# A change to a kernel

A Trainium2 kernel in raw Bass. Each change is traced through the code before it is run; then its result is given, and at the end why.

## The inputs

From the reference program:

~~~python
D_MODEL = 1024
BATCH = 1
SEQ = 1024
DEPTH = 1
DEC_BATCH = 8
DEC_SEQ = 1
PAST_LEN = 1024
PAGE_SIZE = 128
N_META = 16
D_RWKV = D_MODEL // 2
RWKV_HEAD = 64
H_RWKV = D_RWKV // RWKV_HEAD
LORA_DECAY = 64
LORA_A = 64
LORA_GATE = 128
D_FOX = D_MODEL // 2
FOX_HEAD = 64
H_FOX = D_FOX // FOX_HEAD
D_FF = 4 * D_MODEL
Q_BLOCK = 128
D_SHIFT = 3 * D_RWKV + LORA_DECAY + LORA_A + LORA_GATE
D_FOX_IN = 3 * D_FOX + H_FOX
D_GATES = 2 * D_MODEL
D_IN = D_SHIFT + D_FOX_IN + D_GATES
RMS_EPS = 1e-6
GN_EPS = 64e-5
kernel_name = 'rwkv7_fox_gated_hybrid_step'
~~~

The reference program's inputs, by name, type and shape:

~~~text
x_prompt: float32 [1, 1024, 1024]
x_sample: float32 [8, 1, 1024]
state_shift: float32 [1, 8, 1792]
state_wkv: float32 [1, 8, 8, 64, 64]
cache_k: float32 [1, 80, 128, 8, 64]
cache_v: float32 [1, 80, 128, 8, 64]
cache_logf: float32 [1, 80, 128, 8]
page_table: int32 [8, 8]
meta_tokens: float32 [16, 1024]
norm_mix: float32 [1, 1024]
w_in: float32 [1, 1024, 5384]
mu_shift: float32 [1, 1792]
w0: float32 [1, 512]
w_decay_up: float32 [1, 64, 512]
a0: float32 [1, 512]
w_a_up: float32 [1, 64, 512]
w_g_up: float32 [1, 128, 512]
k_k: float32 [1, 512]
k_a: float32 [1, 512]
r_k: float32 [1, 8, 64]
ln_x_w: float32 [1, 512]
ln_x_b: float32 [1, 512]
b_forget: float32 [1, 8]
w_br_rwkv: float32 [1, 512, 1024]
w_br_fox: float32 [1, 512, 1024]
w_out: float32 [1, 1024, 1024]
norm_ffn: float32 [1, 1024]
w_ffn_up: float32 [1, 1024, 4096]
w_ffn_down: float32 [1, 4096, 1024]
norm_final: float32 [1024]
~~~

## The kernel

This version passes the check below. Parts that the changes do not touch are left out, as marked.

~~~python
from contextlib import ExitStack
import numpy as np
import concourse.bass as bass
from concourse import mybir
from concourse.alu_op_type import AluOpType as ALU
F32 = mybir.dt.float32
F32R = mybir.dt.float32r
I32 = mybir.dt.int32
ACT = mybir.ActivationFunctionType
AX = mybir.AxisListType
P = 128
D = 1024
KT = D // P
T_META, SEQ, DEC = 16, 1024, 8
TP = T_META + SEQ
TS = TP + DEC
TT = 1050
NG, G = 3, TT // 3
C = 104
NC = TP // C
HD = 64
NH = 8
HP = NH // 2
# ... lines 24 to 33 left out
N_LV = 7
# ... lines 35 to 38 left out
PV_RW, PV_FOX, PV_GATE, PV_BR, PV_OUT, PV_FF = 7, 6, 8, 8, 4, 32
V_FOX0 = PV_RW
V_GATE0 = V_FOX0 + PV_FOX
V_BR0 = V_GATE0 + PV_GATE
V_OUT0 = V_BR0 + PV_BR
V_FF0 = V_OUT0 + PV_OUT
# ... lines 45 to 50 stand in the diff
        self.eng, self.sem, self.base, self.n = eng, sem, 0, 0
    def __call__(self, ins):
# ... lines 53 to 55 left out
    def enter(self, i, per, first=0):
        self.outer, self.per = self.base + self.n, per
        self.base, self.n = i * per + (self.outer - first * per), 0
    def leave(self, count):
        assert self.n == self.per, ("steps in the loop's body", self.n, self.per)
        self.base, self.n = self.outer + count * self.per, 0
class Steps:
    def __init__(self, sem, names):
        self.sem, self.names, self.next = sem, names, 0
# ... lines 65 to 68 left out
    def done(self, ins, name):
        assert self.names[self.next] == name, (self.names[self.next], name)
        self.next = (self.next + 1) % len(self.names)
        ins.then_inc(self.sem, 1)
def build(nc, A):
    with ExitStack() as ctx:
        def sem(name):
            return ctx.enter_context(nc.semaphore(name))
        ctx.enter_context(nc.sbuf_tensor("sb", [P, SB_COLS], F32))
        sb_at = nc.sbuf_base - 4 * SB_COLS
# ... lines 79 to 85 stand in the diff
        ysamp_dram = nc.dram_tensor("ysamp_dram", [DEC, NH, HD], F32, kind="Internal").ap()
        def own(name, at, *dims, dtype=F32):
            assert at + int(np.prod(dims)) <= SB_COLS
            return nc.alloc_sbuf_tensor_at(name, [P, *dims], dtype, offset=sb_at + 4 * at).ap()
        placed = 0
        def keep_tensor(name, *dims):
            nonlocal placed
# ... lines 93 to 101 stand in the diff
        lfT = keep_tensor("log_forget", TT)
        ht_at = placed
        HT = keep_tensor("normed", KT, TT)
        FX = keep_tensor("fox", 12, TT)
        ar = placed
        rw_end = ar + -(-RW_T * TT // 8) * 8
        arena = own("arena", ar, SB_COLS - ar)
        def view(at, *dims):
            n = int(np.prod(dims))
            assert ar <= at and at + n <= SB_COLS, (at, n)
# ... lines 112 to 119 left out
        class Region:
            def __init__(self, at, n):
                self.at, self.end = at, at + n
            def take(self, *dims):
                n = 1
                for d in dims:
                    n *= d
                v = view(self.at, *dims)
                self.at += n
                assert self.at <= self.end, (self.at, self.end)
                return v
# ... lines 131 to 135 left out
        ar_end = SB_COLS - HP * TT - 8 * HP * DEC
# ... lines 137 to 146 left out
        w_in = [sem("w_in0"), sem("w_in1")]
        unit_done = sem("unit_done")
# ... lines 149 to 189 left out
        def pe_unit_split(pe, v, s, x, ready=None, of=BRO, nk=KT):
# ... lines 191 to 202 left out
            last.then_inc(unit_done, 1)
        def act_split(act, v, s, of=BRO):
            act.wait_ge(w_in[s], 16 * (v + 1))
            if not isinstance(v, int) or v > 0:
                act.wait_ge(unit_done, 2 * v + s - 1)
            act.copy(of[0][s][0], W[:, s]).then_inc(w_hi[s], 1)
        def dve_split(dve, v, s, of=BRO):
            dve.wait_ge(w_hi[s], v + (of[1] + 1))
            dve.tensor_tensor(of[0][s][1], W[:, s], of[0][s][0], ALU.subtract).then_inc(w_split[s], 1)
# ... lines 212 to 228 left out
        def act_rms(act, n):
            rstd = norms[n][2]
            for g in range(NG):
                act.wait_ge(ssum_ready[n], g + 1)
                act.activation(rstd[:, g * G:(g + 1) * G], norm_out(n, g), ACT.Ln, scale=1.0 / D,
                               bias=par[:, V_EPS:V_EPS + 1]).then_inc(rms_ready[n], 1)
            act.wait_ge(rms_ready[n], NG)
            act.activation(rstd, rstd, ACT.Exp, scale=-0.5).then_inc(rms_ready[n], 1)
        def dve_add_square(dve, n, k, slot):
# ... lines 238 to 241 left out
            dve.tensor_tensor(sqsum, sqsum, sq[:, slot], ALU.add).then_inc(sq_added, 1)
        def dve_rms(dve, n):
            dve.wait_ge(rms_ready[n], NG + 1)
# ... lines 245 to 247 left out
        def normed0(dve, k):
            h = HT[:, k, :] if isinstance(k, int) else HT[:, bass.ds(k, 1), :].rearrange("p o n -> p (o n)")
# ... lines 250 to 268 stand in the diff
            s, g = divmod(m, NG)
            if g == NG - 1:
                act.wait_ge(unit_done, 2 * v + (s + 1))
            else:
                act.wait_ge(sub_done, 4 * v + (2 * s + g + 1 - 4 * V_FOX0))
            act.copy(dst, PS[:, 6 + m % 2, 0:G]).then_inc(sub_read, 1)
# ... lines 275 to 282 left out
        HN = NC // 2
        N_UN = HP * HN
        SL = NC + 1
# ... lines 286 to 321 left out
        r_att.at = ar + 6 * HP * C
# ... lines 323 to 371 left out
        gt_done, gt_read = sem("gt_done"), sem("gt_read")
# ... lines 373 to 377 left out
        r_top = Region(ar_end - RW_T * (2 * DEC + 1) - TT - 2 * NH, RW_T * (2 * DEC + 1) + TT + 2 * NH)
        wf4 = view(ar_end, KT, 32)
        GT_at = r_top.at - HP * TT
        GT = view(GT_at, HP, TT)
        assert r_rw.at <= GT_at
# ... lines 383 to 390 left out
        prep_stored, bg_stored, bg_in = sem("prep_stored"), sem("bg_stored"), sem("bg_in")
        st_in, g_stored, g_back = sem("st_in"), [sem("g_stored0"), sem("g_stored1")], [sem("g_back0"), sem("g_back1")]
        r_ch = Region(ar, ar_end - ar)
# ... lines 394 to 400 stand in the diff
        HB, HR = 64, C - 64
        Xm, XTr, XTF = r_ch.take(NH, HB), r_ch.take(NH, HB), r_ch.take(NH, C)
        r_c2 = r_ch
        MK = r_c2.take(NH, 2, C)
        MB = r_c2.take(NH, 2, C)
        T1 = r_c2.take(NH, HB)
        Bm = r_c2.take(NH, HB), r_c2.take(NH, HB)
# ... lines 408 to 419 stand in the diff
                      + [f"prod_{m}{i}" for i in range(2) for m in "kb"] + ["z", "x_0", "x_1"]
                      + [f"{t}_{lv}_{q}" for lv in LEVELS for t in (("t1", "t2x", "t2") if lv < N_LV - 1 else ("t1", "t2"))
# ... lines 422 to 433 left out
        ch_pool = Steps(sem("ch_pool"), [f"bm_{lv}_{b}" for lv in range(N_LV - 1) for b in ("top", "low")] + ["bonus", "gate"])
# ... lines 435 to 461 left out
        def _(sp):
            def load_w(v, s, wait=True):
                if wait:
                    sp.wait_ge(unit_done, 2 * v + s - 1)
                sp.dma_start(W[:, s, :], A["wu"][bass.ds(2 * v + s, 1), :, :].rearrange("o p n -> (o p) n")
                             if not isinstance(v, int) else A["wu"][2 * v + s]).then_inc(w_in[s], 16)
# ... lines 468 to 473 left out
            for k in range(KT):
                if k < 2:
                    load_w(0, k, wait=False)
                sp.dma_start(HT[:, k, :], A["xt"][:, k, :]).then_inc(x_in[k], 16)
# ... lines 478 to 483 left out
            def keep_tile(kind, p, src):
                sp.dma_start(chunk_dram[:, kind, p, :], src[:, p, 0:TP]).then_inc(prep_stored, 16)
# ... lines 486 to 505 left out
            def load_chunk(c):
                here = slice(c * C, (c + 1) * C) if isinstance(c, int) else bass.ds(c * C, C)
                sp.dma_start(CH, chunk_dram[:, :, :, here]).then_inc(st_in, 16)
# ... lines 509 to 516 left out
            def load_bg(c):
                sp.wait_ge(ch_pool.sem, ch_pool.before(c))
                here = slice(c * C, (c + 1) * C) if isinstance(c, int) else bass.ds(c * C, C)
                sp.dma_start(BGc, bg_dram[:, :, here]).then_inc(bg_in, 16)
            def sp_chunk(c, gates, more, lf_of):
# ... lines 522 to 526 left out
                if lf_of is not None:
                    load_lf(lf_of)
                for s in range(2):
                    if gates:
                        sp_gate(c - C_FOX, s)
                    load_w(c + (V_FOX0 + 1), s)
            def sp_gate(x, s):
                sp.wait_ge(sub_read, 2 * NG * x + (2 * NG * PV_FOX + NG * s + NG + 2))
                dst = gate_dram[2 * x + s] if isinstance(x, int) else gate_dram[bass.ds(2 * x + s, 1)]\
                    .rearrange("o p n -> (o p) n")
                sp.dma_start(dst, SGs[:, s]).then_inc(g_stored[s], 16)
            sp.wait_ge(prep_stored, 16 * 6 * HP)
# ... lines 539 to 547 stand in the diff
                sp_chunk(c, False, True, c)
            with sp.Fori(C_FOX, DEC) as c:
                sp_chunk(c, True, True, c)
            sp_chunk(NC - 2, True, True, None)
            sp_chunk(NC - 1, True, False, None)
            sp.wait_ge(ch_pe.sem, ch_pe.before(NC))
            sp.wait_ge(ch_dve.sem, ch_dve.before(NC))
# ... lines 555 to 561 left out
            def spread(dst, kind):
                for e in range(2):
                    sp.dma_start(dst[e * HD:(e + 1) * HD].rearrange("p b h k -> p (b h k)"),
                                 samp_dram[kind, e * (DEC // 2):(e + 1) * (DEC // 2), :]
# ... lines 566 to 649 left out
            for g in range(NG):
                for j in range(KT // 2):
                    sp.wait_ge(out_made, KT * g + 2 * j + 2)
                    sp.dma_start(A["o_y"][:, 2 * j:2 * j + 2, g * G:(g + 1) * G],
                                 HT[:, 2 * j:2 * j + 2, g * G:(g + 1) * G]).then_inc(out_stored, 16)
            sp.wait_ge(kv_stored, 16)
            sp.wait_ge(sp_stored, 16)
            sp.wait_ge(out_stored, 16 * (2 + NG * KT // 2))
        @block.tensor
        def _(pe):
            def first_tile(k, s):
# ... lines 661 to 667 left out
                if k == KT - 1:
                    last.then_inc(unit_done, 1)
# ... lines 670 to 708 left out
            pe.wait_ge(ksq_read, NG * HP)
            def gate_low(n0, n1):
                for n in range(n0, n1):
                    p, g = divmod(n, NG)
                    if n >= 2:
                        pe.wait_ge(gt_read, n - 1)
# ... lines 715 to 735 left out
            fill0 = Filler(pe, V_FOX0)
            for p in range(HP):
# ... lines 738 to 740 left out
                for g in range(NG):
                    last = pe.matmul(PS[:, 3 * (p % 2) + g, 0:G], blk, prk[p][:, g * G:(g + 1) * G], start=True,
# ... lines 743 to 746 left out
                else:
                    fill0.run(4)
            pe.sem_inc(ch_pe.sem, 1)
            def y_back(c):
                pe.wait_ge(ch_dve.sem, ch_dve.after(c, "norm"))
                for p in range(HP):
# ... lines 753 to 759 stand in the diff
                    for p in range(HP):
                        last = pe.transpose(PS[0:C, bank, p * P:(p + 1) * P], src[:, p], ident)
                    ch_pe.done(last, name)
                def vcols(h):
                    at = h % HP * P + h // HP * HD
                    return slice(at, at + HD)
                def hrows(h):
                    return slice(h // HP * HD, (h // HP + 1) * HD)
                def by_halves(bank, j, lhs, rhs, h=None):
                    at = slice(j * HB, (j + 1) * HB)
                    a = lhs[:, (bank % 2) * 4 + j]
                    b = rhs if h is None else rhs[:, h]
# ... lines 772 to 818 left out
                for lv in LEVELS[:-1]:
                    for q in range(2):
                        if q == 0:
                            pe.wait_ge(ch_pool.sem, ch_pool.after(c, f"bm_{lv}_low"))
# ... lines 823 to 891 left out
                for h, e, p, rows in by_rows():
                    last = pe.matmul(s_out(rows, p), Bn[0:C, vcols(h)], NU[0:C, h * HD:(h + 1) * HD], start=False,
                                     stop=(p == HP - 1), skip_group_check=True)
                ch_pe.done(last, "s")
                fill.run()
                if c == NC - 1:
                    y_back(c)
            for c in range(NC):
                pe_chunk(c)
            pe.wait_ge(ch_act.sem, ch_act.before(NC))
            for kind in range(6):
                last = pe.transpose(PS[0:HP * DEC, kind // 4, kind % 4 * P:(kind % 4 + 1) * P],
                                    d_col[:, kind].rearrange("p a b -> p (a b)"), ident)
            last.then_inc(ds_pe, 1)
            def pe_v(ts):
                for t in ts:
                    if t >= 2:
                        pe.wait_ge(vt_read, t - 1)
                    for hp in range(HP):
# ... lines 911 to 917 stand in the diff
            pe.wait_ge(ds_dve, 4)
            for p in range(HP):
# ... lines 920 to 922 left out
            Filler(pe, V_BR0 - 1).run()
            pe.wait_ge(vt_read, NC)
            pe.wait_ge(sub_read, 2 + 2 * NG * PV_FILL)
# ... lines 926 to 1148 left out
        def _(act):
# ... lines 1150 to 1170 left out
            for p in range(HP):
                act.wait_ge(ksq_read, NG * (p + 1))
# ... lines 1173 to 1179 left out
            act.copy(g3(f_part), grp(0)).then_inc(f_kept, 1)
            act.wait_ge(mixed, RW_T)
            act.activation(RW[:, 13, :], RW[:, 13, :], ACT.Sigmoid).then_inc(pa, 1)
            def gate_kept(n0, n1):
                for n in range(n0, n1):
                    p, g = divmod(n, NG)
                    act.wait_ge(gt_done, n + 1)
                    if p < HP:
                        act.copy(GT[:, p, g * G:(g + 1) * G], PS[:, 6 + n % 2, 0:G]).then_inc(gt_read, 1)
                    else:
                        act.activation(lfT[0:NH, g * G:(g + 1) * G], PS[0:NH, 6 + n % 2, 0:G], ACT.Identity,
                                       bias=par[0:NH, V_BF:V_BF + 1]).then_inc(gt_read, 1)
# ... lines 1192 to 1199 left out
            gate_kept(2 * HP, NG * HP + NG)
            act.sem_inc(f_read, 1)
            act.wait_ge(gt_read, NG * HP + NG)
            act.sem_inc(sub_read, 2)
            act.wait_ge(bb_made, HP)
            for kind, src in ((1, KK), (2, BB), (3, RW[:, HP:2 * HP]), (5, RW[:, 2 * HP:3 * HP])):
                order(act.copy(d_col[:, kind], src[:, :, TP:TS]))
            order(act.copy(bg_col[:, HP:2 * HP], GT[:, :, TP:TS]))
            order(act.activation(d_col[:, 0], LW[:, :, TP:TS], ACT.Exp, scale=-E_HALF))
            act.sem_inc(d_col_ready, 1)
            act.wait_ge(bon_made, HP)
            order(act.copy(bg_col[:, 0:HP], BON[:, :, TP:TS]))
# ... lines 1212 to 1215 left out
            def gate_out(x, m):
                s, g = divmod(m, NG)
# ... lines 1218 to 1224 stand in the diff
                    else:
                        s, g = divmod(m, NG)
                        act_fill(act, c + V_FOX0, m, FX[:, bass.ds(2 * c + s, 1), g * G:(g + 1) * G]
# ... lines 1228 to 1230 left out
                here = bass.ds(c * C, C)
# ... lines 1232 to 1234 left out
                ch_act.done(act.copy(Vc, CH[:, 2]), "v")
                wait(ch_dve, "scan_3")
                ch_act.done(act.activation(E1, Lc, ACT.Exp, scale=-E_HALF), "e1")
                ch_act.done(act.activation(E3, Lc, ACT.Exp, scale=E_HALF), "e3")
                wait(ch_dve, "lm")
                ch_act.done(act.activation(E2, Lm, ACT.Exp, scale=-E_HALF), "e2")
                out(0)
# ... lines 1242 to 1247 stand in the diff
                    return ap[0:C, 4 * q:4 * q + 4].rearrange("p a b -> p (a b)")
                for q in range(2):
                    wait(ch_pe, f"x_{q}")
                    ch_act.done(act.copy(quad(Xm, q), PS[0:C, q, 0:4 * HB]), f"x_{q}")
                out(2)
                for lv in LEVELS:
                    for q in range(2):
                        wait(ch_pe, f"t1_{lv}_{q}")
                        if lv > 1:
                            wait(ch_pe, f"t2_{lv - 1}_{q}")
                        part = slice(0, C) if lv < N_LV - 1 else low
# ... lines 1259 to 1264 stand in the diff
                out(4)
                wait(ch_dve, "var")
                ch_act.done(act.activation(gst[0:C, 2], gst[0:C, 1], ACT.Ln, scale=1.0 / HD,
                                           bias=par[0:C, V_GEPS:V_GEPS + 1]), "ln")
                wait(ch_act, "ln")
                ch_act.done(act.activation(gst[0:C, 3], gst[0:C, 2], ACT.Exp, scale=-0.5), "rstd")
                out(5)
                act.wait_ge(bg_in, 16 * c + 16)
                wait(ch_pe, "yt")
                for p in range(HP):
# ... lines 1275 to 1284 stand in the diff
                     PS[0:HP * DEC, 0:2, :].rearrange("p a b -> p (a b)")[:, 0:6 * P]).then_inc(ds_act, 1)
# ... lines 1286 to 1291 stand in the diff
                           bias=cst[0:NH, C_ONE:C_ONE + 1]).then_inc(f_read, 1)
            def gate_pair(x):
                for m in range(2 * NG):
                    gate_out(x, m)
                    s, g = divmod(m, NG)
                    if g == NG - 1:
                        act.wait_ge(sub_read, 2 * NG * x + (2 * NG * PV_FOX + NG * s + NG + 2))
                        act.dma_start(gate_dram[2 * x + s] if isinstance(x, int) else
                                      gate_dram[bass.ds(2 * x + s, 1)].rearrange("o p n -> (o p) n"), SGs[:, s])\
                           .then_inc(g_stored[s], 16)
                        v = 2 * x + (2 * (V_GATE0 + 1) + s)
                        act.dma_start(W[:, s, :], A["wu"][v] if isinstance(x, int) else
                                      A["wu"][bass.ds(v, 1), :, :].rearrange("o p n -> (o p) n")).then_inc(w_in[s], 16)
            gate_pair(NC - C_FOX)
            for t in range(NC):
                act.wait_ge(vt_ready, t + 1)
                act.copy(vnat[0:C, t, :], PS[0:C, 3 + t % 2, :]).then_inc(vt_read, 1)
            with act.Fori(NC - C_FOX + 1, PV_GATE - 1) as x:
# ... lines 1310 to 1358 left out
            for k in range(HP):
                act.copy(YS[0][:, k], YT[:, k, :]).then_inc(yh_made, 1)
            act_split(act, V_BR0, 1, of=BRO)
            act.wait_ge(da_step, 11)
            for k in range(HP):
                act.copy(FOXS[0][:, k], FX[:, k, :]).then_inc(fh_made, 1)
# ... lines 1365 to 1429 left out
        def _(dve):
# ... lines 1431 to 1434 left out
            for k in range(KT):
                dve.wait_ge(x_in[k], 16)
                dve.wait_ge(h0_hi, k + 1)
                dve.scalar_tensor_tensor(H0[1][:, k], HT[:, k, :], par[:, V_NM + k:V_NM + k + 1],
                                         H0[0][:, k].bitcast(F32), ALU.mult, ALU.subtract).then_inc(h0_ready, 1)
# ... lines 1440 to 1451 left out
            def mix_pair(i, more, tiles=range(2)):
                for s in tiles:
# ... lines 1454 to 1456 left out
                    dve.wait_ge(unit_done, 2 * i + (s + 1))
# ... lines 1458 to 1466 left out
                    dve.scalar_tensor_tensor(cut(0, TT), mtmp, par[:, bass.ds(2 * i + (V_MU + s), 1)],
                                             cut(0, TT), ALU.mult, ALU.add).then_inc(mixed, 1)
# ... lines 1469 to 1494 left out
            def bonus(p):
                dve.wait_ge(krk_done, p + 1)
                dve.tensor_tensor(g3(BON[:, p]), grp(p % 2), g3(RW[:, 2 * HP + p, :]), ALU.mult).then_inc(bon_made, 1)
            for p in range(HP):
                r_, k_ = RW[:, p, :], RW[:, HP + p, :]
                dve.wait_ge(lora_read, 2 * p + 2)
                order(dve.tensor_scalar(mtmp, BB[:, p], 1.0, par[:, V_KA + p:V_KA + p + 1], ALU.subtract, ALU.mult))
                order(dve.scalar_tensor_tensor(k_, mtmp, 1.0, k_, ALU.add, ALU.mult))
# ... lines 1503 to 1505 left out
            for p in range(HP):
                bonus(p)
# ... lines 1508 to 1514 left out
            order(dve.memset(XTF[low, :, top], 0.0))
            order(dve.tensor_copy(identP[top], ident[top, 0:HB]))
# ... lines 1517 to 1523 stand in the diff
                    ch_dve.done(ins, name)
                    dve.wait_ge(ch_dve.sem, ch_dve.after(c, name))
                dve.wait_ge(ch_pe.sem, ch_pe.before(c))
                dve.wait_ge(st_in, 16 * c + 16)
                for p in range(HP):
                    done(dve.tensor_tensor_scan(Lc[:, p], ones[:, 0:C], CH[:, 3, p], 0.0, ALU.mult, ALU.add),
                         f"scan_{p}")
                done(dve.tensor_tensor(Lm, Lc, CH[:, 3], ALU.subtract), "lm")
                wait(ch_act, "e1")
                done(dve.tensor_tensor(AR[:, :, 1], CH[:, 0], E1, ALU.mult), "r")
                wait(ch_act, "e3")
                done(dve.tensor_tensor(Kc, CH[:, 1], E3, ALU.mult), "k")
                done(dve.tensor_tensor(Bc, CH[:, 5], E3, ALU.mult), "b")
                wait(ch_act, "e2")
                done(dve.tensor_tensor(AR[:, :, 0], CH[:, 4], E2, ALU.mult), "a")
                wait(ch_pe, "nat_b")
# ... lines 1540 to 1545 stand in the diff
                        wait(ch_pe, f"prod_{m}{i}")
                        done(dve.tensor_tensor(
                            dst[0:C].rearrange("p (e a) x t -> p e a (x t)", e=2)[:, :, 2 * i:2 * i + 2],
                            PS[0:C, bank:bank + 2, 0:4 * C].rearrange("p e (a n) -> p e a n", a=2),
                            cm, ALU.mult), f"mask_{m}{i}")
                wait(ch_pool, "bm_0_low")
                done(dve.tensor_tensor(XTr[0:C], identP[0:C].unsqueeze(1).to_broadcast([C, NH, HB]),
                                       Bm[0][0:C], ALU.subtract), "xt_init")
                def quad(ap, q):
                    return ap[0:C, 4 * q:4 * q + 4].rearrange("p a b -> p (a b)")
                for lv in LEVELS:
                    def moved(bank, part, n):
                        return PS[part, bank, 0:4 * HB].rearrange("p (a b) -> p a b", a=4)[:, :, 0:n]
                    if lv < N_LV - 1:
                        part = slice(0, C) if lv < N_LV - 2 else top
                        for q in range(2):
                            wait(ch_pe, f"t2x_{lv}_{q}")
                            done(dve.tensor_tensor(quad(Xm, q)[part], quad(Xm, q)[part], PS[part, 2 + q, 0:4 * HB],
                                                   ALU.subtract), f"x_{lv}_{q}_x")
                    for q in range(2):
                        wait(ch_pe, f"t2_{lv}_{q}")
                        four = slice(4 * q, 4 * q + 4)
                        if lv < N_LV - 2:
                            done(dve.tensor_tensor(quad(XTr, q), quad(XTr, q), PS[0:C, 4 + q, 0:4 * HB],
                                                   ALU.subtract), f"x_{lv}_{q}_xt")
                        elif lv < N_LV - 1:
                            done(dve.tensor_tensor(XTF[top, four, top], XTr[top, four], moved(4 + q, top, HB),
                                                   ALU.subtract), f"x_{lv}_{q}_xt")
                            done(dve.tensor_tensor(XTF[low, four, low], XTr[low, four, 0:HR], moved(4 + q, low, HR),
                                                   ALU.subtract), f"x_{lv}_{q}_xl")
# ... lines 1576 to 1581 stand in the diff
                    return ap.unsqueeze(2).to_broadcast([C, NH, HD])
                def by_head(ap):
                    return ap.rearrange("p (e a v) -> p e a v", e=2, a=HP)
                def spread4(k):
                    return gst[0:C, k].rearrange("p (e a) -> p e a", e=2).unsqueeze(3).to_broadcast([C, 2, HP, HD])
                y = PS[0:C, 2:4, 0:HP * HD].rearrange("p e (a v) -> p e a v", a=HP)
                ych = Yc[0:C].rearrange("p (a e v) -> p e a v", a=HP, e=2)
                wait(ch_pe, "y")
                done(dve.tensor_reduce(gst[0:C, 0].rearrange("p (e a) -> p e a", e=2), y, AX.X, ALU.add), "sum")
                done(dve.tensor_scalar(gst[0:C, 0], gst[0:C, 0], 1.0 / HD, None, ALU.mult), "mean")
                wait(ch_pe, "s")
                done(dve.tensor_tensor(St, St, PS[:, 1, 0:HP * HD].rearrange("p (a b) -> p a b", a=HP),
                                       ALU.add), "state_sum")
                done(dve.tensor_tensor(St, St, E1[:, :, C - 1:C].to_broadcast([P, HP, HD]), ALU.mult), "state")
                done(dve.tensor_tensor(ych, y, spread4(0), ALU.subtract), "center")
                done(dve.tensor_tensor(by_head(Zm[0:C]), ych, ych, ALU.mult), "sq")
                done(dve.tensor_reduce(gst[0:C, 1].rearrange("p (e a) -> p e a", e=2), by_head(Zm[0:C]), AX.X,
# ... lines 1599 to 1604 stand in the diff
            order(dve.memset(f_ones[0:NH], 1.0))
            order(dve.tensor_tensor_scan(f_c[0:NH], f_ones[0:NH], lfT[0:NH, 0:TP], 0.0, ALU.mult, ALU.add))
# ... lines 1607 to 1612 left out
            for e in range(2):
                half = slice(e * HD, (e + 1) * HD)
                for hp in range(HP):
                    for s in range(2):
                        at = (hp * DEC + HP * s) * 32 + 2 * hp + e
                        order(dve.tensor_scalar(flat_q[half, at:at + 3 * 40 + 1:40],
                                                FX[half, hp, TP + HP * s:TP + HP * s + HP], SCALE, None, ALU.mult))
                order(dve.scalar_tensor_tensor(
                    qkd[half].rearrange("p b (a e) -> p a b e", e=2)[:, :, :, e], FX[half, 0:HP, TP:TS], SCALE,
                    FX[half, HP:2 * HP, TP:TS], ALU.mult, ALU.mult))
# ... lines 1623 to 1641 left out
            dve.tensor_tensor(dS, dS, dT, ALU.add).then_inc(ds_dve, 1)
# ... lines 1643 to 1645 left out
            dve.tensor_reduce(dU, dT, AX.X, ALU.add).then_inc(ds_dve, 1)
# ... lines 1647 to 1710 left out
            def dve_decode(u):
                if K_END < u < K_END + 5:
                    dve.wait_ge(pv_done, u - 1)
                if u == K_END:
# ... lines 1715 to 1717 left out
                    dve.tensor_tensor(lft, lft, lfd, ALU.add).then_inc(da_step, 1)
# ... lines 1719 to 1773 left out
            def low_y(k):
                dve.wait_ge(yh_made, k + 1)
                dve.tensor_tensor(YS[1][:, k], YT[:, k, :], YS[0][:, k], ALU.subtract).then_inc(y_split, 1)
# ... lines 1777 to 1794 left out
            for k in range(HP):
                dve.wait_ge(fh_made, k + 1)
                dve.tensor_tensor(FOXS[1][:, k], FX[:, k, :], FOXS[0][:, k], ALU.subtract).then_inc(f_split, 1)
            dve.sem_inc(sg_used, 2)
            with dve.Fori(0, KT) as n:
                for s in range(2):
                    dst = MG[:, bass.ds(n, 1), :].rearrange("p o n -> p (o n)") if s == 0 else gtmp
                    dve.wait_ge(sg_ready, 2 * n + (s + 1))
                    dve.wait_ge(unit_done, 2 * n + (2 * V_BR0 + s + 1))
# ... lines 1804 to 1810 left out
                dve.tensor_tensor(dst, dst, gtmp, ALU.add).then_inc(mg_ready, 1)
                dve_split(dve, n + (V_BR0 + 1), 1, of=BRO)
                dve.wait_ge(mgh_made, n + 1)
                dve.tensor_tensor(MGS[1][:, tile, :].rearrange("p o n -> p (o n)"), dst,
                                  MGS[0][:, tile, :].rearrange("p o n -> p (o n)"), ALU.subtract).then_inc(mg_split, 1)
# ... lines 1816 to 1818 left out
            def residual(j, unit, s):
                dst = g3(XT[:, bass.ds(2 * j + s, 1), :].rearrange("p o n -> p (o n)"))
                dve.wait_ge(unit_done, unit)
                dve.tensor_tensor(dst, dst, grp(s), ALU.add).then_inc(evac[s], 1)
            for k in range(KT):
# ... lines 1824 to 1827 left out
                dve.scalar_tensor_tensor(HS[1][k], XT[:, k, :], par[:, V_NF + k:V_NF + k + 1],
                                         HS[0][:, k].bitcast(F32), ALU.mult, ALU.subtract).then_inc(h_ready, 1)
# ... lines 1830 to 1832 left out
            def dve_up(c):
                with dve.Fori(0, KT // 2) as j:
                    for s in range(2):
                        dve.wait_ge(unit_done, 2 * KT * c + 2 * j + (2 * V_FF0 + s + 1))
# ... lines 1837 to 1841 left out
                        dve.tensor_tensor(FS[1][:, dst].rearrange("p o n -> p (o n)"), RL[s],
                                          FS[0][:, dst].rearrange("p o n -> p (o n)"),
                                          ALU.subtract).then_inc(ff_ready, 1)
# ... lines 1845 to 1863 left out
            def end_add(g):
                part = XT[:, KT - 1, g * G:(g + 1) * G]
                dve.wait_ge(end_done, g + 1)
                dve.tensor_tensor(part, part, PS[:, NG + g, 0:G], ALU.add).then_inc(end_added, 1)
# ... lines 1868 to 1883 left out
        def _(pool):
            pool.sem_inc(ch_pool.sem, 1)
            with pool.Fori(0, NC) as c:
                pool.wait_ge(ch_dve.sem, ch_dve.after(c, "mask_b1"))
                for lv in range(N_LV - 1):
# ... lines 1889 to 1892 left out
                    for part, name in ((top, "top"), (low, "low")):
                        n = part.stop - part.start
                        mask = cst[part, C_LV + lv * C + part.start:C_LV + lv * C + part.stop]
                        ch_pool.done(pool.tensor_tensor(Bm[lv % 2][part, :, 0:n], MB[part, :, 0, part],
                                                        mask.unsqueeze(1).to_broadcast([n, NH, n]), ALU.mult),
                                     f"bm_{lv}_{name}")
                        pool.wait_ge(ch_pool.sem, ch_pool.after(c, f"bm_{lv}_{name}"))
# ... lines 1900 to 1909 stand in the diff
            pool.tensor_tensor(YT[:, :, TP:TS], YT[:, :, TP:TS], bg_col[:, HP:2 * HP], ALU.mult).then_inc(o_done, 1)
            mask = cst[0:C, C_AM:C_AM + C].unsqueeze(1)
            def first_masks(i):
                pool.wait_ge(nc_in[i % 2], 16 * (i // 2 + 1))
                last = (NC - 1) * C
                pool.tensor_tensor(nc8[i % 2][0:C, :, last:], nc8[i % 2][0:C, :, last:],
                                   mask.to_broadcast([C, 2, C]), ALU.add)
                pool.tensor_tensor(nc5[i % 2][0:C].rearrange("p e (b t) -> p (e b) t", t=C),
                                   nc8[i % 2][0:C, :, 0:HN * C], mask.to_broadcast([C, 2 * HN, C]), ALU.add)\
                    .then_inc(nc_masked, 1)
            def next_masks(i, a):
                pool.wait_ge(tt_done, tt_upto[3 * (HN * i + a) + 2])
                down, up = (NC - 2 - a) * C, a * C
                pool.tensor_tensor(nc8[i % 2][0:C, :, down:down + C], nc8[i % 2][0:C, :, down:down + C],
                                   mask.to_broadcast([C, 2, C]), ALU.add)
# ... lines 1925 to 1950 left out
def lay_out(inp):
# ... lines 1952 to 1964 left out
    gates = np.stack([gr, gf], 1).reshape(2 * KT, P, D)
# ... lines 1966 to 1995 left out
    sp = o["o_sp"].reshape(2, HD, HP, HD).transpose(2, 0, 3, 1).reshape(NH, HD, HD)
# ... lines 1997 to 2016 left out
~~~

## The check

Each version is built for the chip and then run in the instruction-level simulator with its race detector on. The run must end, and the outputs must be finite and agree with the reference within bounds. A version can fail by a data race, a semaphore race, a deadlock, NaN or inf, wrong values, a read of memory that it has not written, or a refusal by the build. The simulator fills memory that was never written with NaN and refuses most reads of bytes that still belong to an earlier tile. The race detector takes semaphore waits and drains, with what follows from them, as order. Queue order serves between TensorE's matmuls and transposes, except in the row-tile case below; on another engine it does not order a compute instruction's write after an earlier compute instruction's read, whatever the distance. It also counts as data races, when nothing orders them, two engines on one PSUM bank and 32-partition quadrant, reads included; two matmuls from different row tiles of one tiling mode into one bank and quadrant; and two Pool instructions in which different Q7 cores both read or both write the same 16 partitions, the cores being counted from each operand's start partition. A wait on an engine's compute instruction covers its earlier compute instructions. Most reads of SBUF or PSUM bytes last written under another tensor's name are refused, padding included.

## Change 1, to the kernel above

~~~diff
--- before.py
+++ after.py
@@ -45,6 +45,7 @@
 PAIRS = V_FF0 + PV_FF
 PV_FILL = PV_FOX + PV_GATE
 C_FOX = PV_FOX
+NS = 6
 SB_COLS = 56904
 class Order:
     def __init__(self, eng, sem):
@@ -79,7 +80,7 @@
         PT_SB = ctx.enter_context(nc.sbuf_tensor("page_ids", [1, DEC * NPG], I32))
         PS = ctx.enter_context(nc.psum_tensor("ps", [P, 8, 512], F32))
         chunk_dram = nc.dram_tensor("chunk_dram", [P, 6, HP, TP], F32, kind="Internal").ap()
-        bg_dram = nc.dram_tensor("bg_dram", [P, HP, TP], F32, kind="Internal").ap()
+        bg_dram = nc.dram_tensor("bg_dram", [P, 2 * HP, TP], F32, kind="Internal").ap()
         gate_dram = nc.dram_tensor("gate_dram", [2 * KT, P, TT], F32, kind="Internal").ap()
         cneg_dram = nc.dram_tensor("cneg_dram", [NH, TP], F32, kind="Internal").ap()
         samp_dram = nc.dram_tensor("samp_dram", [6, DEC, NH * HD], F32, kind="Internal").ap()
@@ -93,9 +94,11 @@
             at, placed = placed, placed + -(-int(np.prod(dims)) // 8) * 8
             return own(name, at, *dims)
         cst = keep_tensor("constants", C_ALL)
+        w_at = placed
         W = keep_tensor("weights", 2, D)
         wl_at = placed
         wl = keep_tensor("lora_weights", 512)
+        wg_at = placed
         wg = keep_tensor("gate_weights", 512)
         wf = keep_tensor("forget_weights", KT, NH)
         par = keep_tensor("params", V_ALL)
@@ -250,19 +253,31 @@
             gain = par[:, V_NM + k:V_NM + k + 1] if isinstance(k, int) else par[:, bass.ds(k + V_NM, 1)]
             dve.scalar_tensor_tensor(h, h, gain, norms[0][2], ALU.mult, ALU.mult).then_inc(h_ready, 1)
         class Filler:
-            def __init__(self, pe, v):
-                self.pe, self.v = pe, v
-                self.left = [(s, g, k) for s in range(2) for g in range(NG) for k in range(KT)]
+            def __init__(self, pe, v, ns=0, first=None):
+                self.pe, self.v, self.ns, self.first = pe, v, ns, first
+                late = [*range(NS, KT), *range(NS)] if ns or first else range(KT)
+                self.left = [(s, g, i, k) for s in range(2) for g in range(NG) for i, k in enumerate(late)]
             def run(self, n=None):
-                for s, g, k in self.left[:n]:
+                for s, g, i, k in self.left[:n]:
                     m = NG * s + g
-                    if k == 0:
-                        if g == 0:
+                    at = slice(g * G, (g + 1) * G)
+                    if i == 0:
+                        if g == 0 and self.ns:
+                            self.pe.wait_ge(wf_done[s], self.v - V_FOX0)
+                        elif g == 0:
                             self.pe.wait_ge(w_in[s], 16 * self.v + 16)
                         self.pe.wait_ge(sub_read, 2 * NG * self.v + (m + 1 - 2 * NG * V_FOX0))
-                    last = self.pe.matmul(PS[:, 6 + m % 2, 0:G], W[:, s, k * P:(k + 1) * P],
-                                          HT[:, k, g * G:(g + 1) * G], start=(k == 0), stop=(k == KT - 1))
-                    if k == KT - 1:
+                    if m == 0 and self.first is not None and k < NS:
+                        self.pe.wait_ge(self.first, k + 1)
+                    out, w = PS[:, 6 + m % 2, 0:G], W[:, s, k * P:(k + 1) * P]
+                    if k < self.ns:
+                        wl_ = WL[:, s, k * P:(k + 1) * P]
+                        self.pe.matmul(out, fill_w(s, k), HF[:, k, at], start=False, stop=False)
+                        self.pe.matmul(out, fill_w(s, k), HL[:, k, at], start=False, stop=False)
+                        last = self.pe.matmul(out, wl_, HF[:, k, at], start=False, stop=(i == KT - 1))
+                    else:
+                        last = self.pe.matmul(out, w, HT[:, k, at], start=(i == 0), stop=(i == KT - 1))
+                    if i == KT - 1:
                         last.then_inc(unit_done if g == NG - 1 else sub_done, 1)
                 self.left = self.left[n:] if n is not None else []
         def act_fill(act, v, m, dst):
@@ -394,7 +409,7 @@
         CH = r_ch.take(6, HP, C)
         SGs = r_ch.take(2, TT)
         Lc, Lm = r_ch.take(HP, C), r_ch.take(HP, C)
-        E1, E2, E3 = r_ch.take(HP, C), r_ch.take(HP, C), r_ch.take(HP, C)
+        E1, E2, E3 = r_ch.take(HP, C), Lm, r_ch.take(HP, C)
         AR = r_ch.take(HP, 2, C)
         Kc, Bc, Vc = r_ch.take(HP, C), r_ch.take(HP, C), r_ch.take(HP, C)
         Kn, Bn, Vn = r_ch.take(512), r_ch.take(512), r_ch.take(512)
@@ -408,12 +423,34 @@
         identP = r_c2.take(HB)
         top, low = slice(0, HB), slice(HB, C)
         Zm = r_c2.take(512)
-        NU = r_c2.take(512)
+        NU = T1.rearrange("p a b -> p (a b)")
         St = r_ch.take(HP, HD)
-        Yc = r_c2.take(512)
+        Yc = Xm.rearrange("p a b -> p (a b)")
         gst = r_c2.take(4, NH)
-        BGc = r_ch.take(HP, C)
-        assert r_ch.at <= GT_at
+        BGc = r_ch.take(2 * HP, C)
+        hf_at = -(-r_ch.at // 8) * 8
+        HF = own("fill_high", hf_at, NS, TT, dtype=F32R)
+        HL = own("fill_low", ht_at, KT, TT, dtype=F32R)
+        wf_at = hf_at + NS * TT
+        WF = [[(0, NS, own("w_fill0", wf_at, NS * P, dtype=F32R))],
+              [(0, 4, own("w_fill1a", wg_at, 4 * P, dtype=F32R)),
+               (4, NS, own("w_fill1b", wf_at + NS * P, (NS - 4) * P, dtype=F32R))]]
+        WL = own("w_fill_low", w_at, 2, D, dtype=F32R)
+        assert r_ch.at <= GT_at and wf_at + (2 * NS - 4) * P <= ar_end
+        wf_high, wf_done = [sem("wf_high0"), sem("wf_high1")], [sem("wf_done0"), sem("wf_done1")]
+        hf_made, hl_made, h_restored = sem("hf_made"), sem("hl_made"), sem("h_restored")
+        def fill_w(s, k):
+            return [t[:, (k - k0) * P:(k - k0 + 1) * P] for k0, k1, t in WF[s] if k0 <= k < k1][0]
+        def fill_split_high(act, i, s):
+            act.wait_ge(w_in[s], 16 * i + 16 * (V_FOX0 + 1))
+            for k0, k1, t in WF[s]:
+                last = act.copy(t, W[:, s, k0 * P:k1 * P])
+            last.then_inc(wf_high[s], 1)
+        def fill_split_low(dve, i, s):
+            dve.wait_ge(wf_high[s], i)
+            for k0, k1, t in WF[s]:
+                last = dve.tensor_tensor(WL[:, s, k0 * P:k1 * P], W[:, s, k0 * P:k1 * P], t, ALU.subtract)
+            last.then_inc(wf_done[s], 1)
         bonus_added = sem("bonus_added")
         LEVELS = range(1, N_LV)
         ch_pe = Steps(sem("ch_pe"), ["nat_k", "nat_b", "nat_v"]
@@ -539,9 +576,12 @@
             sp.wait_ge(r_copied, 1)
             load_chunk(0)
             for p in range(HP):
+                sp.wait_ge(gt_read, NG * (p + 1))
+                sp.dma_start(bg_dram[:, HP + p, :], GT[:, p, 0:TP]).then_inc(bg_stored, 16)
+            for p in range(HP):
                 sp.wait_ge(bon_made, p + 1)
                 sp.dma_start(bg_dram[:, p, :], BON[:, p, 0:TP]).then_inc(bg_stored, 16)
-            sp.wait_ge(bg_stored, 16 * HP)
+            sp.wait_ge(bg_stored, 16 * 2 * HP)
             sp.wait_ge(sh_stored, 16)
             sp.wait_ge(ids_in, 16)
             with sp.Fori(0, C_FOX) as c:
@@ -753,7 +793,7 @@
                     last = pe.transpose(PS[:, 0, p * C:(p + 1) * C], Yc[0:C, p * P:(p + 1) * P], ident[0:C, 0:C])
                 ch_pe.done(last, "yt")
             def pe_chunk(c):
-                fill = Filler(pe, c + V_FOX0) if c else fill0
+                fill = Filler(pe, c + V_FOX0, NS, hl_made if c == 1 else None) if c else fill0
                 def wait(steps, name):
                     pe.wait_ge(steps.sem, steps.after(c, name))
                 def natural(src, bank, name):
@@ -911,7 +951,7 @@
                         last = pe.transpose(PS[0:C, 3 + t % 2, hp * P:(hp + 1) * P],
                                             FX[:, 2 * HP + hp, t * C:(t + 1) * C], ident)
                     last.then_inc(vt_ready, 1)
-            Filler(pe, V_GATE0 + (NC - C_FOX)).run()
+            Filler(pe, V_GATE0 + (NC - C_FOX), first=h_restored).run()
             pe_v(range(NC))
             with pe.Fori(V_GATE0 + (NC - C_FOX) + 1, V_BR0 - 1) as v:
                 Filler(pe, v).run()
@@ -1218,7 +1258,7 @@
                 if g == 0:
                     act.wait_ge(g_stored[s], 16 * x + 16)
                 act_fill(act, x + V_GATE0, m, SGs[:, s, g * G:(g + 1) * G])
-            def act_chunk(c, gates):
+            def act_chunk(c, gates, early=True, late=True):
                 def out(m):
                     if gates:
                         gate_out(c - C_FOX, m)
@@ -1242,6 +1282,8 @@
                 out(1)
                 wait(ch_pe, "nat_k")
                 ch_act.done(act.copy(Kn[0:C], PS[0:C, 0, :]), "nat_k")
+                if early:
+                    fill_split_high(act, c, 1)
                 wait(ch_pe, "z")
                 ch_act.done(act.copy(Zm[0:C].rearrange("p (e n) -> p e n", e=2), PS[0:C, 2:4, 0:HP * HD]), "z")
                 def quad(ap, q):
@@ -1259,6 +1301,12 @@
                         ch_act.done(act.copy(quad(T1, q)[part], PS[part, q, 0:4 * HB]), f"t1_{lv}_{q}")
                     if lv == 4:
                         out(3)
+                    if lv == 5 and late:
+                        fill_split_high(act, c + 1, 0)
+                    if not early:
+                        if lv == 1:
+                            act.wait_ge(bg_stored, 16 * 2 * HP)
+                        act.copy(HF[:, lv - 1], HT[:, lv - 1, :]).then_inc(hf_made, 1)
                 wait(ch_pe, "u")
                 ch_act.done(act.mul(NU[0:C].rearrange("p (e n) -> p e n", e=2), PS[0:C, 4:6, 0:HP * HD],
                                     -1.0), "nu")
@@ -1275,10 +1323,12 @@
                     ch_act.done(act.activation(YT[:, p, here], PS[:, 0, p * C:(p + 1) * C], ACT.Identity,
                                                scale=par[:, V_LW + p:V_LW + p + 1],
                                                bias=par[:, V_LB + p:V_LB + p + 1]), f"y_{p}")
-            with act.Fori(0, C_FOX) as c:
+            act_chunk(0, False, early=False)
+            with act.Fori(1, C_FOX) as c:
                 act_chunk(c, False)
-            with act.Fori(C_FOX, NC) as c:
+            with act.Fori(C_FOX, NC - 1) as c:
                 act_chunk(c, True)
+            act_chunk(NC - 1, True, late=False)
             act.wait_ge(ch_pe.sem, ch_pe.before(NC))
             act.wait_ge(ds_pe, 1)
             act.copy(d_nat[0:HP * DEC].rearrange("p k c -> p (k c)"),
@@ -1286,6 +1336,7 @@
             act.wait_ge(sp_stored, 16)
             act.wait_ge(ch_pool.sem, ch_pool.before(NC))
             act.wait_ge(f_read, 1)
+            act.wait_ge(h_restored, NS)
             order(act.activation(f_t[0:NH], lfT[0:NH], ACT.Abs))
             order(act.activation(f_t[0:NH], f_t[0:NH], ACT.Exp, scale=-1.0))
             act.activation(f_t[0:NH], f_t[0:NH], ACT.Ln,
@@ -1517,7 +1568,7 @@
             order(dve.tensor_copy(identP[low], ident[low, HB:2 * HB]))
             order(dve.memset(YT[:, :, TS:TT], 0.0))
             dve.sem_inc(ch_dve.sem, 1)
-            with dve.Fori(0, NC) as c:
+            def dve_chunk(c, early=True, late=True):
                 def wait(steps, name):
                     dve.wait_ge(steps.sem, steps.after(c, name))
                 def done(ins, name):
@@ -1540,6 +1591,8 @@
                 done(dve.tensor_copy(Bn[0:C], PS[0:C, 1, :]), "nat_b")
                 wait(ch_pe, "nat_v")
                 done(dve.tensor_copy(Vn[0:C], PS[0:C, 3, :]), "nat_v")
+                if early:
+                    fill_split_low(dve, c, 1)
                 cm = cst[0:C, C_CM:C_CM + 2 * C].unsqueeze(1).unsqueeze(1).to_broadcast([C, 2, 2, 2 * C])
                 for i in range(2):
                     for m, dst, bank in (("k", MK, 4), ("b", MB, 0)):
@@ -1576,6 +1629,8 @@
                         else:
                             done(dve.tensor_scalar(XTF[top, four, low], moved(4 + q, top, HR), -1.0, None, ALU.mult),
                                  f"x_{lv}_{q}_xt")
+                if late:
+                    fill_split_low(dve, c + 1, 0)
                 def heads(ap):
                     return ap.rearrange("p (h v) -> p h v", h=NH)
                 def spread(ap):
@@ -1599,6 +1654,18 @@
                                        ALU.add), "var")
                 wait(ch_act, "rstd")
                 done(dve.tensor_tensor(ych, ych, spread4(3), ALU.mult), "norm")
+            dve_chunk(0, early=False)
+            dve.wait_ge(hf_made, NS)
+            dve.wait_ge(unit_done, 2 * V_FOX0 + 2)
+            for k in range(NS):
+                dve.tensor_tensor(HL[:, k], HT[:, k, :], HF[:, k], ALU.subtract).then_inc(hl_made, 1)
+            with dve.Fori(1, NC - 1) as c:
+                dve_chunk(c)
+            dve_chunk(NC - 1, late=False)
+            dve.wait_ge(unit_done, 2 * (V_FOX0 + NC - 1) + 2)
+            for k in range(NS):
+                dve.tensor_tensor(HT[:, k, :], HL[:, k].bitcast(F32), HF[:, k].bitcast(F32), ALU.add)\
+                   .then_inc(h_restored, 1)
             dve.wait_ge(f_read, 2)
             order(dve.tensor_scalar(lfT[0:NH], lfT[0:NH], 0.0, None, ALU.min))
             order(dve.tensor_tensor(lfT[0:NH], lfT[0:NH], f_t[0:NH], ALU.subtract))
@@ -1900,10 +1967,10 @@
                 pool.wait_ge(bg_in, 16 * c + 16)
                 pool.wait_ge(ch_act.sem, ch_act.after(c, f"y_{HP - 1}"))
                 here = YT[:, :, bass.ds(c * C, C)]
-                ch_pool.done(pool.tensor_tensor(here, here, BGc, ALU.add), "bonus")
+                ch_pool.done(pool.tensor_tensor(here, here, BGc[:, 0:HP], ALU.add), "bonus")
                 pool.wait_ge(ch_pool.sem, ch_pool.after(c, "bonus"))
                 pool.sem_inc(bonus_added, 1)
-                ch_pool.done(pool.tensor_tensor(here, here, GT[:, :, bass.ds(c * C, C)], ALU.mult), "gate")
+                ch_pool.done(pool.tensor_tensor(here, here, BGc[:, HP:2 * HP], ALU.mult), "gate")
             pool.wait_ge(ds_act, 2 + HP)
             pool.tensor_tensor(YT[:, :, TP:TS], YT[:, :, TP:TS], bg_col[:, 0:HP], ALU.add).then_inc(o_done, 1)
             pool.wait_ge(o_done, 1)
~~~

### Trace

**1. The hunks in order.**
- `NS = 6`.
- `bg_dram` grows to `2 * HP` planes.
- `w_at` and `wg_at` record addresses.
- `Filler` takes k in the order 6, 7, 0..5 when `ns` or `first` is set. For k<6 it uses three float32r products into banks 6/7.
- `E2` becomes `Lm`, `NU` becomes `T1`, `Yc` becomes `Xm`. `BGc` doubles.
- New names: `HF`, `HL` (on `HT`), `WF`, `WL` (on `W`), with semaphores `wf_high`, `wf_done`, `hf_made`, `hl_made`, `h_restored`.
- SP also stores `GT`.
- ScalarE and VectorE peel chunk 0 and chunk 9 out of their loops and add splits.
- Pool reads the gate from `BGc`.

**2. Filler trips.** V_FOX0=7, V_GATE0=13, NC=10, C_FOX=6.
- c=0: `fill0` is unit 7, plain fp32, k=0..7.
- c=1: unit 8, `ns=6`, `first=hl_made`. c=5: unit 12. c=9: unit 16. The filler after the chunks is unit 17, plain, with `first=h_restored`.
- In each split group `start=(i == 0)` falls on k=6 and `stop` on k=5, the third product at i=7. Only one matmul clears the bits and the rest add, all in bank 6 or 7. The sum is high·high + high·low + low·high, plus exact k=6,7.

**3. Weight semaphore counts.**
- PE asks `wf_done[s] >= v - V_FOX0`, which is c.
- s=0: `late` at chunks 0..8 gives 1..9. s=1: `early` at chunks 1..9 gives 1..9. Both match.
- `fill_split_high(act, c + 1, 0)` at c=0 waits `w_in[0] >= 16 + 128 = 144`, which is unit 8. At c=9, s=1, it is 144+128=272, unit 16.
- Unit 17 is never split, so `W` is still raw there and PE waits `w_in` 288.

**4. Weight overwrites.** Could SP reload `W` while a split reads it? `load_w` waits `unit_done`, PE's unit follows `wf_done`, and that follows `wf_high`. The chain orders both readers and the `WL` write. `WF[0]` is rewritten only after `w_in[0]`, whose DMA waited for the previous unit's s=0. The DMA writes all of `W`, so columns for k=6,7 keep the name "weights" and are read under it, while k<6 is read as `w_fill_low` after that write.

**5. Can the early split deadlock?** VectorE now blocks before the masks until ScalarE passes `out(1)`, which needs PE to have issued m=1. Does PE wait for a mask first? `nat_k` lies in bank 0 and `prod_b0` uses banks 0,1, so `prod_b0` has to follow ScalarE's `nat_k` copy, itself after `out(1)`. The names order k0, b0, k1, b1, and the second prod_k reuses bank 4 after `mask_k0`. The 16 entries must therefore precede the first mask wait if the passing code ran at all. `m=3` needs `sub_read` 4, hence `out(1)`; ScalarE's next item is `nat_k`, PE's first step of the chunk. The exact `fill.run` counts are left out.

**6. Can the late split deadlock?** At lv 5 ScalarE waits for the next s=0 weights. `load_w` needs unit c+7, s=0 done, and `out(2)` before the levels already waited for that (`unit_done` 2v+1). For gates, `sp_gate(…, 0)` needs only `out(2)`. No circle appears; `load_lf` is not printed.

**7. HF and HL creation.** Levels 1..6 copy `HT[:, 0..5]`, so `hf_made` reaches 6. VectorE waits 6 and `unit_done` 16, the end of unit 7, so no earlier PE read of `HT[:, 0..5]` remains. Could the shift store still read `sh_out`, which lies under `HF[:, 5]`? SP waits `sh_stored` before chunk 0's `load_w(8, 0)`, and ScalarE's late split at lv 5 hangs on that load, so the store is ordered before the copy into `HF[:, 5]` at lv 6. PE at c=1 waits `hl_made` k+1 for m=0; later m follow in queue order.

**8. What HF overwrites.** HF and `w_fill0` reach up to `ar_end`, over `GT` and the top region. ScalarE waits `bg_stored` 128 at lv 1: eight DMAs, the full total, after SP's `prep_stored` wait. ScalarE's own reads of `GT` and `BON` went through `order`. VectorE's `mtmp` uses precede `bon_made`. `w_fill1a` takes exactly 512 columns of `wg`, whose use is before the chunks.

**9. Moved small buffers.**
- `E2` on `Lm`: exponential in place after "lm"; VectorE reads it for "a", and the next write of `Lm` is a chunk later on VectorE, whose `done` waits on itself.
- `NU` on `T1`: written after PE's "u", behind every t2 read. The next `T1` write waits PE's next-chunk t1, which follows PE's reads of `NU`.
- `Yc` on `Xm`: "center" follows PE's "y" and "s". The next chunk's `Xm` copy follows ScalarE's `wait(ch_pe, "yt")`, PE's last `Yc` read.

**10. Gate through DRAM.** Stores wait `gt_read` 3, 6, 9, 12, one pair's groups each. `load_bg` moves all eight planes and itself waits for Pool's previous chunk; Pool waits `bg_in`. Columns TP:TS still use `bg_col`.

**11. Restore.** VectorE waits `unit_done` 34, unit 16 complete, then rebuilds `HT` under its own name. That wait follows PE's `hl_made` wait, ordering VectorE's re-read of `HL`. PE's unit 17 waits `h_restored`. `f_t` waits 6, and VectorE's `f_ones` follows through `f_read`. The copy into `d_nat`, and the sample DMAs after it, come before that wait; if any lay on `HF`, the restore would race. Their addresses are left out, so this stays open.

**12. Space and legality.** The new assert bounds `wf_at + 1024` by `ar_end`=52448. The printed chunk takes sum to about 18292, and with HF and WF 25616 above `ar`. The constants' widths are not printed, so the total cannot be formed. The float32r operands are written as float32r by ScalarE or VectorE, and columns of 350 fit a bank.

**13. Weighing.** Every printed order closes. The riskiest new access is VectorE writing `HL` over `HT`, closed by `dve.wait_ge(hf_made, NS)` and `dve.wait_ge(unit_done, 2 * V_FOX0 + 2)`. The residual risks are the unseen decode buffers beside `HF`, and the fit. A pass is the likelier result; failing that, a data race near the restore.

Verdict before the run: it passes the check (chance of passing: 72 in 100).

### Result

The version was refused by the build.

~~~text
AssertionError: SBUF tensor w_fill0_80 offset=206800 not aligned to 32
  line 2080, in kernel: build(nc, aps)
  line 435, in build: WF = [[(0, NS, own("w_fill0", wf_at, NS * P, dtype=F32R))],
  line 90, in own: return nc.alloc_sbuf_tensor_at(name, [P, *dims], dtype, offset=sb_at + 4 * at).ap()
~~~

## Trying a fix

The message says that `w_fill0` was placed at byte offset 206800, which is not a multiple of 32: it is 32 * 6462 + 16. `own` turns a column into `sb_at + 4 * at`, so a tensor needs a column that is a multiple of 8, as `keep_tensor` provides. The change rounds `hf_at` to 8 and then sets `wf_at = hf_at + NS * TT`. With NS = 6 and TT = 1050 that adds 6300 columns, or 25200 bytes, which leaves 16 over a multiple of 32. `HF` itself is aligned. A repair can round the length of `HF` up to 6304 columns. Doing so in `wf_at` also aligns `w_fill1b`, which starts NS * P = 768 columns later, and the following assert bounds the rounded address. The other new tensors start at recorded, rounded addresses.

~~~diff
--- before.py
+++ after.py
@@ -432,5 +432,5 @@
         HF = own("fill_high", hf_at, NS, TT, dtype=F32R)
         HL = own("fill_low", ht_at, KT, TT, dtype=F32R)
-        wf_at = hf_at + NS * TT
+        wf_at = hf_at + -(-NS * TT // 8) * 8
         WF = [[(0, NS, own("w_fill0", wf_at, NS * P, dtype=F32R))],
               [(0, 4, own("w_fill1a", wg_at, 4 * P, dtype=F32R)),
~~~

`w_fill0` moves to byte 206816, which is 32 * 6463, and `w_fill1b` to 209888, also aligned. The four added columns are not read through `HF` or `w_fill0`. The next assert still requires `wf_at + 1024` to be at most 52448; with these offsets that holds only if `sb_at` is at least 1120, and its value is not printed. A race of the restore with unseen decode buffers also remains possible, so a pass is only moderately likely. Chance of passing: 60 in 100.

The patched version failed with a data race.

~~~text
RaceCondition: Single-core race (core 0)
WRITE(arena_58) without proper synchronization with prior op READ(arena_58) that updates sp_stored to 16, but this WRITE only waited on sp_stored >= 0. The prior op is SDMA packets on HWDGE queue of SP (qSPDynamicHW) engines 0,1,2,3,4,5,6,7,8,9,10,11,12,13,14,15 (#176 on engine 0).
Prior Instruction I-824 :  SP DMACopy wait:S[ch_dve]>=481 out=[dt.float32@out_o_sp_set:[[256, 128], [1, 256]]] in=[dt.float32@arena_58_set+17172:[[30088, 128], [1, 256]]] queue=qSPDynamicHW mode=Copy oob_is_err=True cce_op=AluOpType.bypass single_packet=False ant_dge_precooked=True  update:S[sp_stored]+=16
Current Instruction I-13739 : ACT TensorCopy wait:S[ds_pe]>=1 out=[dt.float32@arena_58_set+16948:[[30088, 32], [1, 768]]] in=[dt.float32@ps_set:[[4096, 32], [1, 768]]]  update:S[ds_act]++1
~~~

### A second try, on top of the first

The alignment fault is gone and both asserts held; a race that it hid now shows. SP stores `St` from arena columns 17172 to 17428 and raises `sp_stored`, while ScalarE's copy into `d_nat` writes 16948 to 17716 and waited only on `ds_pe`. Sharing `E2` and `NU` moved `St` down by 416 + 512 columns, from 18100, into `d_nat`. The existing `act.wait_ge(sp_stored, 16)` comes after that copy. `BGc` now starts at 17460, so Pool's chunk 9 reads meet the same write, and `ch_pool` too is awaited only afterwards. A repair can put these waits before the copy; moving buffers would need unprinted addresses. Decode buffers likely also reach `HF`, so ScalarE's `h_restored` wait moves along, and SP waits for it before its later transfers.

~~~diff
--- before.py
+++ after.py
@@ -593,4 +593,5 @@
             sp.wait_ge(ch_pe.sem, ch_pe.before(NC))
             sp.wait_ge(ch_dve.sem, ch_dve.before(NC))
+            sp.wait_ge(h_restored, NS)
             sp.dma_start(A["o_sp"], St).then_inc(sp_stored, 16)
             sp.dma_start(dS.rearrange("p b h k -> p (b h k)"), A["st"]).then_inc(ds_load, 16)
@@ -1331,11 +1332,11 @@
             act_chunk(NC - 1, True, late=False)
             act.wait_ge(ch_pe.sem, ch_pe.before(NC))
+            act.wait_ge(sp_stored, 16)
+            act.wait_ge(ch_pool.sem, ch_pool.before(NC))
+            act.wait_ge(h_restored, NS)
             act.wait_ge(ds_pe, 1)
             act.copy(d_nat[0:HP * DEC].rearrange("p k c -> p (k c)"),
                      PS[0:HP * DEC, 0:2, :].rearrange("p a b -> p (a b)")[:, 0:6 * P]).then_inc(ds_act, 1)
-            act.wait_ge(sp_stored, 16)
-            act.wait_ge(ch_pool.sem, ch_pool.before(NC))
             act.wait_ge(f_read, 1)
-            act.wait_ge(h_restored, NS)
             order(act.activation(f_t[0:NH], lfT[0:NH], ACT.Abs))
             order(act.activation(f_t[0:NH], f_t[0:NH], ACT.Exp, scale=-1.0))
~~~

The `d_nat` copy now follows the `St` store, Pool's last read of `BGc` and the last reads of `HF`; transfers that await `ds_act` inherit this. No circle appears: the restore needs, beyond VectorE's own chunk 9 ahead of it, only `unit_done` 34, and Pool's last gate needs only chunk 9's results and `bg_in`. A left-out early transfer onto `BGc`, or a later buffer whose waits relied on the old layout, could still race, but a pass is likelier than not. Chance of passing: 66 in 100.

The patched version passed the check.

The clean run confirms the rounding and the earlier waits together, not each hunk alone; no chip ran it. The patch cures both faults but likely over-orders: SP's `h_restored` wait and the earlier place of ScalarE's rest on a guess that left-out decode buffers reach `HF`, and they hold back the `d_nat` copy, the `St` store and SP's later transfers until the restore, although neither `d_nat` nor `St` lies on `HF`.

## Why change 1 failed

The deciding rule of the first fault is the build's: a tensor placed at a fixed SBUF offset starts on a multiple of 32 bytes, eight F32 columns. Before the change, the printed placements took their starts from `keep_tensor` or from `ar`, whose rounding kept them legal.

The second fault follows another rule: a write must be ordered after each earlier read of the same bytes, under whatever view they were taken. Two regions share the arena here, and only their addresses kept `St` and `BGc` apart from `d_nat`. The chunk's buffers are handed out in sequence, so dropping the separate `E2`, `NU` and `Yc` slid the ones after each of them down: `St` by 928 columns, `BGc` by 1440. Before the change `St` and `BGc` both lay above the end of `d_nat`, and the late waits in ScalarE's stream were enough.

On a chip. The build refuses this version, so no program exists and nothing reaches a chip.

The trace in hindsight. Step 12 went wrong. It weighed space and operand legality for the new tensors but never took the start of each `own(...)` placement modulo eight columns. The code pointed the other way: `keep_tensor`, `rw_end` and `hf_at` are all rounded by eight, and only `wf_at = hf_at + NS * TT` is not. Its figure of 25616 also leaves out the rounding of `hf_at`: `ar` is a multiple of eight and 18292 leaves 4, so HF starts 18296 columns above `ar` and the end is 25620.

Step 9 examined the three buffers that gained a second name, but not those that moved because the takes before them had gone. Step 11 came close: it named the copy into `d_nat` and left its address open, but looked for a clash only with `HF`. The second run placed the copy below `HF`, on `St`. Whether the sample DMAs lie on `HF` stays open, since the patched version puts the restore before the copy that they follow.

Step 8 overstated: "HF and `w_fill0` reach up to `ar_end`" takes the assert's upper bound for the actual extent.

To carry over. Where a change places named tensors at computed SBUF addresses, reduce every start modulo the rounding that the neighbouring placements use, here eight F32 columns, and do it again after each tensor whose length (6 * 1050) is not a multiple of it. Where it removes or shares a buffer in a sequence of takes, recompute every later address and recheck each against the other views of that memory.
